# Two-layer network of feed-forward, RWKV, attention and gated linear recurrence mixers

A Trainium2 kernel in Tile, and a series of changes to it. Each change is traced through the code, then its result is given.

The kernel carries 512 tokens as two streams of 256 through two layers of feed-forward blocks and mixers, with each stream's residual kept in SBUF as `x0` or `x1`. `run` walks a job list: it loads each weight tile by DMA on the sync queue, splits it into two float32r parts on ScalarE and VectorE, and `mm3` multiplies with three matmuls into a PSUM bank. The normalisation scale is computed beside the matmuls by small generator tasks (`rstd`), and the mixers are tasks too; `fill` steps them between matmuls and a `("need", name)` entry runs one to its end. Tiles of one tag share its `bufs` slots. The framework records every access of a tile and adds the semaphore waits, so what orders two accesses is the order in which the code issues them.

## The inputs

The reference program's inputs, by name, type and shape:

~~~text
x: float32 [1, 512, 1024]
norm_g: float32 [2, 3, 1024]
ffn1_wg: float32 [2, 1024, 2816]
ffn1_wu: float32 [2, 1024, 2816]
ffn1_wd: float32 [2, 2816, 1024]
ffn2_wg: float32 [2, 1024, 2816]
ffn2_wu: float32 [2, 1024, 2816]
ffn2_wd: float32 [2, 2816, 1024]
ev_w_in: float32 [1, 1024, 3328]
ev_w_out: float32 [1, 1024, 1024]
rw_mu: float32 [1, 1792]
rw_w0: float32 [1, 512]
rw_w2: float32 [1, 64, 512]
rw_a0: float32 [1, 512]
rw_a2: float32 [1, 64, 512]
rw_g2: float32 [1, 128, 512]
rw_k_k: float32 [1, 512]
rw_k_a: float32 [1, 512]
rw_r_k: float32 [1, 8, 64]
rw_lnx_w: float32 [1, 512]
rw_lnx_b: float32 [1, 512]
od_w_in: float32 [1, 1024, 4096]
od_w_out: float32 [1, 1024, 1024]
hg_norm_w: float32 [1, 1024]
hg_lb_logits: float32 [2, 1024]
final_g: float32 [1024]
~~~

## The kernel

This version passes the check below. Parts that the changes do not touch are left out, as marked.

~~~python
from contextlib import ExitStack
import numpy as np
import concourse.bass as bass
import concourse.tile as tile
from concourse import mybir
F32 = mybir.dt.float32
F32R = mybir.dt.float32r
I32 = mybir.dt.int32
U8 = mybir.dt.uint8
AF = mybir.ActivationFunctionType
ALU = mybir.AluOpType
AX = mybir.AxisListType
PSUM = bass.MemoryType.PSUM
D = 1024
S = 512
KT = 8
FT = 22
N = 256
GRP = ((0, 4), (4, 8), (8, 12), (12, 16), (16, 19), (19, 22))
EXPM05 = 0.6065306597126334
EPS = 1e-6
LNX_EPS = 64e-5
AHEAD = 2
LOADS = 2
TICK = 2
BACK = 3.0
PAR = {}
_c = 0
for _n, _w in (("norm_g", 48), ("final_g", 8), ("rw_mu", 14), ("rw_w0", 4), ("rw_a0", 4),
               ("rw_k_k", 4), ("rw_k_a", 4), ("rw_r_k", 4), ("rw_lnx_w", 4), ("rw_lnx_b", 4),
               ("hg_norm_w", 8), ("hg_lb_logits", 16)):
    PAR[_n] = _c
    _c += _w
NPAR = _c
RLEV = (1, 2, 4, 8, 16, 32)
HLEV = (1, 2, 4, 8, 16, 32, 64)
CST = {}
_c = 0
for _n, _w in (("ident", 128), ("id64", 64), ("blk", 128), ("gmask", 128), ("reset", 128), ("dist", 512),
               ("sel", 2), ("ones", 1), ("qs", 4)):
    CST[_n] = (_c, _w)
    _c += _w
NCST = _c
NMR, NMH = 2 * len(RLEV), len(HLEV)
NMSK = NMR * 64 + NMH * 128
def _consts():
    p = np.arange(128)[:, None]
    c = np.arange(128)[None, :]
    c64 = c[:, :64]
    j = np.arange(512)[None, :] - 384
    s, t = p % 64, c % 64
    v = {"ident": p == c, "id64": s == c64, "blk": (p // 64) == (c // 64),
         "gmask": np.where(c < 64, s < t, s <= t), "reset": np.broadcast_to((c % 64) != 0, (128, 128)),
         "dist": np.where(p - j >= 0, p - j, 1e34), "sel": (p // 64) == np.arange(2)[None, :],
         "ones": p >= 0, "qs": -(2.0 ** (2 * np.arange(4)[None, :] + p // 64 + 1)) / 8}
    z = np.concatenate([np.asarray(v[n], np.float32) for n in CST], 1)
    m = []
    for b in RLEV:
        m.append(((s // (2 * b)) == (c64 // (2 * b))) & ((s // b) % 2 == 1) & ((c64 // b) % 2 == 0))
    for b in RLEV:
        m.append(((s // (2 * b)) == (c64 // (2 * b))) & ((s // b) % 2 == 0) & ((c64 // b) % 2 == 1))
    for b in HLEV:
        m.append(((p // (2 * b)) == (c // (2 * b))) & ((p // b) % 2 == 0) & ((c // b) % 2 == 1))
    return z, np.concatenate([np.asarray(x, np.float32) for x in m], 1)
class Clock:
    def __init__(self):
        self.free = {"pe": 0.0, "dve": 0.0, "act": 0.0, "pool": 0.0}
        self.chain, self.last = 0.0, None
    def start(self, t):
        self.chain, self.last = t, None
    def op(self, eng, cost):
        t = max(self.free[eng], self.chain + (0.0 if eng == self.last else 0.15))
        self.free[eng] = self.chain = t + cost
        self.last = eng
def _size(ap):
    n = 1
    for x in ap.shape[1:]:
        n *= x
    return n
class Eng:
    def __init__(self, eng, name, clock):
        self.eng, self.name, self.clock = eng, name, clock
    def __getattr__(self, attr):
        f = getattr(self.eng, attr)
        name, clock = self.name, self.clock
        def call(*args, **kw):
            n = _size(args[0])
            if name == "pe":
                w, x = args[1], args[2]
                m = _size(w)
                if kw.get("is_transpose") or attr == "transpose":
                    cost = 0.109
                elif w.dtype == F32R:
                    cost = max(_size(x) / 2400, 0.00084 * m) + 0.002
                else:
                    cost = 2 * max(2 * _size(x) / 2400, 0.00084 * m)
            elif name == "dve":
                r = {"reciprocal": 6.4, "tensor_copy": 0.6, "tensor_scalar": 0.7, "memset": 1.0}.get(attr, 1.045)
                cost = 0.065 + n * r / 1000
            elif name == "act":
                cost = 0.1 + n * 0.85 / 1000
            else:
                cost = 0.1 + n * 2.2 / 1000
            clock.op(name, cost)
            return f(*args, **kw)
        return call
class Task:
    def __init__(self, name, gen, deps, clock):
        self.name, self.gen, self.deps, self.ready, self.done = name, gen, deps, clock, False
class Stream:
    pass
class K:
    def __init__(self, tc, ctx, a):
# ... lines 114 to 117 left out
        self.v = Eng(nc.vector, "dve", self.clk)
        self.s = Eng(nc.scalar, "act", self.clk)
        self.g = Eng(nc.gpsimd, "pool", self.clk)
        self.mm = self.pe.matmul
        self.n = 0
        self.tasks, self.named, self.marks = [], {}, {}
        self.pending = None
        self.ticks = 0
        self.cp = ctx.enter_context(tc.tile_pool(name="const", bufs=1))
        self.wp = ctx.enter_context(tc.tile_pool(name="wts", bufs=1))
        self.hp = ctx.enter_context(tc.tile_pool(name="act", bufs=1))
        self.ppm = ctx.enter_context(tc.tile_pool(name="pmm", bufs=3, space=PSUM))
        self.ppx = ctx.enter_context(tc.tile_pool(name="pmx", bufs=5, space=PSUM))
        self.st = []
        for i in range(2):
            st = Stream()
            st.i = i
            st.x = self.t(self.cp, [128, KT, N], F32, f"x{i}", 1)
            st.acc = None
            st.hready = 0.0
            self.st.append(st)
        self.par = self.t(self.cp, [128, NPAR], F32, "par", 1)
        self.cst = self.t(self.cp, [128, NCST], F32, "cst", 1)
        self.msk = self.t(self.cp, [128, NMSK], U8, "msk", 1)
        for i in range(4):
            nc.sync.dma_start(self.st[0].x[:, 2 * i:2 * i + 2], a["x"][0][:, 2 * i:2 * i + 2])
        nc.sync.dma_start(self.par, a["par"])
        nc.sync.dma_start(self.cst, a["cst"])
        self.ident, self.id64, self.blk = self.c("ident"), self.c("id64"), self.c("blk")
        self.gmask, self.sel, self.ones = self.c("gmask"), self.c("sel"), self.c("ones")
    def late_consts(self):
        nc = self.nc
        nc.sync.dma_start(self.st[1].x, self.a["x"][1])
        for i in range(0, NMSK, 1024):
            n = min(1024, NMSK - i)
            m = self.t(self.wp, [128, n], F32, "wr", 1 + LOADS)
            nc.sync.dma_start(m, self.a["msk"][:, i:i + n])
            nc.gpsimd.tensor_copy(self.msk[:, i:i + n], m)
    def t(self, pool, shape, dtype, tag, bufs):
        self.n += 1
        return pool.tile(shape, dtype, tag=tag, name=f"{tag}_{self.n}", bufs=bufs)
    def bank(self, *shape):
        return self.t(self.ppx, [128, *shape], F32, "b", 5)
    def mbank(self, *shape):
        return self.t(self.ppm, [128, *shape], F32, "m", 3)
    def c(self, name):
        o, w = CST[name]
        return self.cst[:, o:o + w]
    def p(self, name, i, n=1):
        o = PAR[name] + i
        return self.par[:, o:o + n]
    def rmask(self, i):
        return self.msk[:, i * 64:i * 64 + 64].unsqueeze(1).to_broadcast([128, 4, 64])
    def hmask(self, i):
        o = NMR * 64 + i * 128
        return self.msk[:, o:o + 128].unsqueeze(1).to_broadcast([128, 4, 128])
    def spawn(self, name, gen, deps=()):
        t = Task(name, gen, [self.named[d] for d in deps], 0.0)
        self.named[name] = t
        self.tasks.append(t)
        return t
    def step(self, t):
        self.clk.start(t.ready)
        try:
            next(t.gen)
            t.ready = self.clk.chain
        except StopIteration:
            t.ready = self.clk.chain
            t.done = True
            self.tasks.remove(t)
    def eligible(self):
        r = []
        for t in self.tasks:
            if all(d.done for d in t.deps):
                if t.deps:
                    t.ready = max([t.ready] + [d.ready for d in t.deps])
                    t.deps = []
                r.append(t)
        return r
    def fill(self, until, most=1):
        clk = self.clk
        while most:
# ... lines 200 to 203 left out
            for t in self.eligible():
                if t.ready <= now:
                    self.step(t)
                    break
            else:
                return
    def need(self, name):
        t = self.named[name]
        while not t.done:
            r = self.eligible()
            assert r, (name, [x.name for x in self.tasks])
            self.step(min(r, key=lambda x: x.ready))
    def flush(self, between=None):
        gen, t = self.pending or (None, 0.0)
        self.pending = None
        while gen:
            self.clk.start(t)
            gen = next(gen, True) is None and gen
            t = self.clk.chain
            if between:
                between()
                between = None
        if between:
            between()
    def run(self, jobs):
        units = [j for j in jobs if j[0] == "job"]
        raws, ws = [], []
        def load(n):
            while len(raws) < min(n, len(units)):
                _, src, shape, _, _ = units[len(raws)]
                raw = self.t(self.wp, [128, *shape], F32, "wr", 1 + LOADS)
                self.nc.sync.dma_start(raw, src)
                raws.append(raw)
        def split_hi(n):
            load(n + 1 + LOADS)
            hi = self.t(self.wp, list(raws[n].shape), F32R, "wh", AHEAD + 1)
            self.clk.start(0.0)
            self.s.copy(hi, raws[n])
            return hi, self.clk.chain
        def split_lo(n, hi, t):
            self.clk.start(t)
            raw = raws[n]
            raws[n] = None
            lo = self.t(self.wp, list(raw.shape), F32R, "wl", AHEAD + 1)
            self.v.tensor_tensor(lo, raw, hi.bitcast(F32), op=ALU.subtract)
            ws.append((hi, lo, self.clk.chain))
        for i in range(min(AHEAD, len(units))):
            split_lo(i, *split_hi(i))
        ui = 0
        for j in jobs:
            if j[0] == "job":
                n = ui + AHEAD
                if n < len(units):
                    h = split_hi(n)
                    self.flush(lambda: split_lo(n, *h))
                else:
                    self.flush()
                hi, lo, t = ws[ui]
                ws[ui] = None
                ui += 1
                t = max(t, j[4]())
                self.fill(t)
                self.clk.start(t)
                ev = j[3]((hi, lo))
                if ev:
                    self.pending = ev(), self.clk.chain
            elif j[0] == "call":
                self.flush()
                j[1]()
            elif j[0] == "need":
                self.need(j[1])
        self.flush()
    def split(self, hi, lo, src):
        self.s.copy(hi, src)
        self.v.tensor_tensor(lo, src, hi.bitcast(F32), op=ALU.subtract)
    def mm3(self, out, w, x, first, last):
        self.mm(out, w[0], x[0], start=first, stop=False)
        self.mm(out, w[0], x[1], start=False, stop=False)
        self.mm(out, w[1], x[0], start=False, stop=last)
        self.ticks += 1
        if self.ticks % TICK == 0:
            c = self.clk.chain, self.clk.last
            self.fill(0.0)
            self.clk.chain, self.clk.last = c
    def rsqrt(self, x, w, tag="rqy"):
        v = self.v
        i = self.t(self.hp, [128, w], I32, "rqi", 4)
        y = self.t(self.hp, [128, w], F32, tag, 4)
        z = self.t(self.hp, [128, w], F32, "rqz", 4)
        v.tensor_single_scalar(i, x.bitcast(I32), 1, op=ALU.logical_shift_right)
        v.tensor_scalar(y.bitcast(I32), i, -1.0, float(0x5f3759df), op0=ALU.mult, op1=ALU.add)
        for _ in range(3):
            v.tensor_tensor(z, x, y, op=ALU.mult)
            v.scalar_tensor_tensor(z, z, -0.5, y, op0=ALU.mult, op1=ALU.mult)
            v.scalar_tensor_tensor(y, z, 1.5, y, op0=ALU.add, op1=ALU.mult)
        return y
    def squares(self, st, i):
        q = self.t(self.hp, [128, 2, N], F32, "tmp", 2)
        self.s.activation(q, st.x[:, 2 * i:2 * i + 2], AF.Square)
        if i == 0:
            st.acc = self.t(self.hp, [128, N], F32, "acc", 2)
            self.v.tensor_tensor(st.acc, q[:, 0], q[:, 1], op=ALU.add)
        else:
            for j in range(2):
                self.v.tensor_tensor(st.acc, st.acc, q[:, j], op=ALU.add)
    def planes(self, st):
        return tuple(self.t(self.hp, [128, KT, N], F32R, f"{n}{st.i}", 1) for n in ("hh", "hl"))
    def scaled(self, st, gi, i):
        if i == 0:
            st.h = self.planes(st)
        for k in (2 * i, 2 * i + 1):
            g = self.p("norm_g", gi * 8 + k)
            self.s.activation(st.h[0][:, k], st.x[:, k], AF.Copy, scale=g)
            self.v.scalar_tensor_tensor(st.h[1][:, k], st.x[:, k], g, st.h[0][:, k].bitcast(F32),
                                        op0=ALU.mult, op1=ALU.subtract)
        if i < 2:
            st.hready = self.clk.chain
    def rstd(self, st):
        ss = self.bank(2)
        for j in range(2):
            self.mm(ss[:, j:j + 1], st.acc[:, j * 128:(j + 1) * 128], self.ones, start=True, stop=True)
        ms = self.t(self.hp, [128, 2], F32, "ms2", 2)
        self.v.tensor_scalar(ms, ss, 1.0 / D, EPS, op0=ALU.mult, op1=ALU.add)
        st.r = self.rsqrt(ms, 2, f"r{st.i}")
        yield
        bc = self.bank(2, 128)
        for j in range(2):
            self.mm(bc[:, j], st.r[:, j:j + 1].to_broadcast([128, 128]), self.ident, start=True, stop=True)
        st.bc = self.t(self.hp, [128, N], F32, f"bc{st.i}", 1)
        self.s.copy(st.bc, bc.rearrange("p a b -> p (a b)"))
    def norm(self, st, name, last=False):
        def go():
            t = self.clk.chain
            self.spawn(name, self.final(st) if last else self.rstd(st)).ready = t
        return [("call", go)]
    def bc2(self, st):
        return st.bc.unsqueeze(1).to_broadcast([128, 2, N])
    def first(self, st):
        for i in range(4):
            self.scaled(st, 0, i)
            self.squares(st, i)
            yield
        yield from self.rstd(st)
    def final(self, st):
        yield from self.rstd(st)
        for i in range(4):
            f = self.t(self.hp, [128, 2, N], F32, "tmp", 2)
            for k in range(2):
                self.v.scalar_tensor_tensor(f[:, k], st.x[:, 2 * i + k], self.p("final_g", 2 * i + k), st.bc,
                                            op0=ALU.mult, op1=ALU.mult)
            self.nc.sync.dma_start(self.a["out"][st.i][:, 2 * i:2 * i + 2], f)
    def ffn(self, st, l, which, norm, nxt, then):
        a = self.a
        jobs = []
        gu, wd = a[f"f{which}gu"][l], a[f"f{which}d"][l]
        env = {}
        def gate(f):
            def go(w):
                env["o"] = o = self.mbank(2, N)
                for k in range(KT):
                    self.mm3(o[:, 0], (w[0][:, k], w[1][:, k]), (st.h[0][:, k], st.h[1][:, k]), k == 0, k == KT - 1)
            return go
        def up(f):
            def go(w):
                o = env["o"]
                for k in range(KT):
                    self.mm3(o[:, 1], (w[0][:, k], w[1][:, k]), (st.h[0][:, k], st.h[1][:, k]), k == 0, k == KT - 1)
                def ev():
                    self.v.tensor_tensor(o, o, self.bc2(st), op=ALU.mult)
                    u = self.t(self.hp, [128, N], F32, "tu", 2)
                    self.s.activation(u, o[:, 0], AF.Tanh, scale=0.5)
                    yield
                    self.v.scalar_tensor_tensor(u, u, 1.0, o[:, 0], op0=ALU.add, op1=ALU.mult)
                    self.v.scalar_tensor_tensor(u, u, 0.5, o[:, 1], op0=ALU.mult, op1=ALU.mult)
                    hl = env[f] = (self.t(self.hp, [128, N], F32R, "ah", 6), self.t(self.hp, [128, N], F32R, "al", 6))
                    self.split(*hl, u)
                return ev
            return go
        def down(i, f0, f1):
            def go(w):
# ... lines 384 to 388 left out
                def ev():
                    xs = st.x[:, 2 * i:2 * i + 2]
                    self.v.scalar_tensor_tensor(xs, o, 0.5, xs, op0=ALU.mult, op1=ALU.add)
                    yield
                    if f1 == FT:
                        if nxt is not None:
                            self.scaled(st, nxt, i)
                        self.squares(st, i)
                return ev
            return go
        def hr():
            return st.hready
        def r0():
            return 0.0
        def gus(f):
            for s, fn in ((0, gate), (1, up)):
                jobs.append(("job", gu[f, s].rearrange("p (k c) -> p k c", k=KT), (KT, 128), fn(f), hr))
                if f == 0 and s == 1:
                    jobs.append(("need", norm))
        nf = 0
        for gi, (f0, f1) in enumerate(GRP):
            upto = FT if gi >= len(GRP) - 2 else f1 + 1
            while nf < upto:
                gus(nf)
                nf += 1
            m = f1 - f0
            for i in range(4):
                src = wd[i][:, 2 * f0 * 128:2 * f1 * 128].rearrange("p (d k c) -> p d k c", d=2, k=m)
                jobs.append(("job", src, (2, m, 128), down(i, f0, f1), r0))
        return jobs + self.norm(st, then, nxt is None)
    def out_proj(self, st, wo, need, nxt, then):
        jobs = [("need", need)]
        env = {}
        def go(d):
            def f(w):
# ... lines 424 to 430 left out
                def ev():
                    xs = st.x[:, d - 1:d + 1]
                    self.v.tensor_tensor(xs, o, xs, op=ALU.add)
                    yield
                    self.squares(st, d // 2)
                return ev
            return f
        for d in range(KT):
            jobs.append(("job", wo[d].rearrange("p (k c) -> p k c", k=KT), (KT, 128), go(d), lambda: 0.0))
        jobs.append(("call", lambda: [self.scaled(st, nxt, i) for i in range(4)]))
        return jobs + self.norm(st, then)
    def block(self, st, w, o):
        for k in range(KT):
            self.mm3(o, (w[0][:, k], w[1][:, k]), (st.h[0][:, k], st.h[1][:, k]), k == 0, k == KT - 1)
    def rows(self, st, srcs, evac):
# ... lines 446 to 456 left out
                def ev():
                    for j in range(2):
                        evac(j, env["o"][j])
                        yield
                return ev if u == 3 else None
            return f
        for u in range(4):
            jobs.append(("job", srcs[u].rearrange("p (k c) -> p k c", k=2), (2, 512), go(u), lambda: st.hready))
        return jobs
    def setup0(self, pool):
        v, nc = self.v, self.nc
        a = self.a
        self.wa2 = self.t(pool, [128, 512], F32, "wa2", 1)
        nc.sync.dma_start(self.wa2, a["wa2"])
        self.g2 = self.t(pool, [128, 512], F32, "g2", 1)
        nc.sync.dma_start(self.g2, a["g2"])
        d = self.t(pool, [128, 14 + 16], F32, "der0", 1)
        self.clk.start(0.0)
        v.tensor_scalar(d[:, 0:14], self.p("rw_mu", 0, 14), -1.0, 1.0, op0=ALU.mult, op1=ALU.add)
        v.tensor_single_scalar(d[:, 14:18], self.p("rw_w0", 0, 4), 0.5, op=ALU.mult)
        v.tensor_single_scalar(d[:, 18:22], self.p("rw_a0", 0, 4), 0.5, op=ALU.mult)
        v.tensor_single_scalar(d[:, 22:26], self.p("rw_k_a", 0, 4), 0.5, op=ALU.mult)
        v.tensor_single_scalar(d[:, 26:30], self.p("rw_k_a", 0, 4), -0.5, op=ALU.mult)
        self.der0 = d
        self.Kt = self.t(pool, [128, 4, S], F32, "Kt", 1)
        self.V = self.t(pool, [128, 4, 512], F32, "V", 1)
        self.S0 = self.t(pool, [128, 4, 64], F32, "S0", 2)
        self.g.memset(self.S0, 0.0)
        self.carry = self.t(pool, [128, 14], F32, "carry", 2)
        self.g.memset(self.carry, 0.0)
        self.pool = pool
    def proj0(self, st, norm):
        a, half = self.a, st.i
        env = {}
        jobs = []
        def begin():
            pool = self.pool
            st.P = {c: self.t(pool, [128, 4, N], F32, "P" + c, 1) for c in "rkv"}
            st.P["lr"] = self.t(pool, [128, N], F32, "Plr", 1)
            st.P["g"] = self.t(pool, [128, N], F32, "Pg", 1)
            st.Q = self.t(pool, [128, 4, N], F32, "Q", 1)
            env["carry"] = self.t(pool, [128, 14], F32, "carry", 2)
        def go(b):
            def f(w):
                o = self.mbank(N)
                self.block(st, w, o)
                def ev():
# ... lines 504 to 514 left out
                    elif b < 18:
                        self.v.scalar_tensor_tensor(st.Q[:, b - 14], o, self.c("qs")[:, b - 14:b - 13], st.bc,
                                                    op0=ALU.mult, op1=ALU.mult)
                    else:
# ... lines 519 to 521 left out
            return f
        jobs.append(("call", begin))
        bl = lambda bs: [("job", a["ev_in"][b].rearrange("p (k c) -> p k c", k=KT), (KT, 128), go(b),
                          lambda: st.hready) for b in bs]
        jobs += bl([12]) + [("need", norm)] + bl([13, 4, 5, 6, 7, 0, 1, 2, 3, 8, 9, 10, 11])
        def mix():
            self.carry = env["carry"]
            st.y = self.planes(st)
            self.rwkv(st)
        jobs2 = bl(range(14, 22))
        vj = self.rows(st, a["ev_v"], lambda j, o: self.s.activation(self.V[:, half * 2 + j], o, AF.Copy,
                                                                   scale=st.r[:, j:j + 1]))
        jobs += vj + jobs2
        jobs.append(("call", mix))
        jobs.append(("call", lambda: self.spawn(f"moba{half}", self.moba(st))))
        return jobs
    def moba(self, st):
        pool, v, s, mm, half = self.pool, self.v, self.s, self.mm, st.i
        for qi in range(2):
            i = half * 2 + qi
            nk = (i + 1) * 128
            o0 = CST["dist"][0]
            dist = self.cst[:, o0 + 384 - 128 * i:o0 + 512]
            for pr in range(4):
                PTs = []
                for e in range(2):
# ... lines 548 to 552 left out
                    sm = self.t(pool, [128, 4], F32, "mst", 4)
                    v.tensor_tensor_reduce(pe, sb, dist, op0=ALU.add, op1=ALU.min, scale=2.0 ** -(hd + 1),
                                           scalar=3e38, accum_out=sm[:, 0:1])
                    s.activation(pe, pe, AF.Exp, scale=-1.0, bias=sm[:, 0:1], accum_out=sm[:, 1:2])
# ... lines 557 to 560 left out
                    for j in range(i + 1):
                        self.pe.transpose(pt[:, j], pe[:, j * 128:(j + 1) * 128], self.ident)
                    ps = self.t(pool, [128, i + 1, 128], F32, "mpt", 2)
                    s.copy(ps, pt)
# ... lines 565 to 575 left out
    def rwkv(self, st):
        h = st.i
        for q in (2 * h, 2 * h + 1):
            env = {}
            c0, c1 = 2 * q, 2 * q + 1
            self.spawn(f"fe{q}", self.rw_front(st, q, env), ([f"prep{c0 - 1}"] if q else []) + ([f"tail{q - 2}"] if q > 1 else []))
            for c in (c0, c1):
                self.spawn(f"prep{c}", self.rw_prep(st, c, env),
                           [f"fe{q}"] + ([f"prep{c - 1}"] if c else []) + ([f"chain{c - 2}"] if c > 1 else []))
                self.spawn(f"inv{c}", self.rw_inv(env, c), [f"prep{c}"])
                self.spawn(f"chain{c}", self.rw_chain(env, c), [f"inv{c}"] + ([f"chain{c - 1}"] if c else []))
            self.spawn(f"tail{q}", self.rw_tail(st, q, env), [f"chain{c1}"])
    def rw_front(self, st, q, env):
        pool, v, s, mm = self.pool, self.v, self.s, self.mm
# ... lines 590 to 592 left out
        def q4(tag, bufs=1):
            return self.t(pool, [128, 4, 128], F32, tag, bufs)
        def small(out, lhs, rhs):
            for p in range(4):
                mm(out[:, p], lhs(p), rhs, start=True, stop=True)
        lr, sg = P["lr"][:, sl], P["g"][:, sl]
        s.activation(lr[0:64], lr[0:64], AF.Tanh)
        s.activation(sg, sg, AF.Tanh, scale=0.5)
        v.tensor_scalar(sg, sg, 0.5, 0.5, op0=ALU.mult, op1=ALU.add)
        env["kk"] = kk = sq = q4("kk")
# ... lines 603 to 605 left out
        zw = self.bank(4, 128)
        small(zw, lambda p: self.wa2[0:64, p * 128:(p + 1) * 128], lr[0:64])
        L = q4("L")
        for p in range(4):
            s.activation(L[:, p], zw[:, p], AF.Tanh, scale=0.5, bias=der[:, 14 + p:15 + p])
        za = self.bank(4, 128)
        small(za, lambda p: self.wa2[64:128, p * 128:(p + 1) * 128], lr[64:128])
        at = q4("at")
        for p in range(4):
            s.activation(at[:, p], za[:, p], AF.Tanh, scale=0.5, bias=der[:, 18 + p:19 + p])
        ss = self.bank(8)
        for p in range(4):
# ... lines 618 to 643 left out
    def bcast(self, bc, rn):
        for p in range(4):
            for e in range(2):
                self.mm(bc[64 * e:64 * e + 64, p], rn[:, 2 * p + e:2 * p + e + 1].to_broadcast([128, 64]), self.ident,
                        start=True, stop=True)
    def rw_prep(self, st, c, env):
# ... lines 650 to 655 left out
        def p4(tag, w=64, bufs=1):
            return self.t(pool, [128, 4, w], F32, tag, bufs)
        AR = z["AR"] = self.t(pool, [128, 4, 2, 64], F32, "AR", 2)
        BK = self.t(pool, [128, 4, 2, 64], F32, "BK", 1)
# ... lines 660 to 671 left out
        SV = z["SV"] = [p4(f"SV{e}", 64, 2) for e in range(2)]
# ... lines 673 to 702 left out
        for p in range(4):
            for e in range(2):
                h = slice(64 * e, 64 * e + 64)
                mm(ab[h, p], Ga[h, e, p], self.id64[h], start=True, stop=True)
        v.copy_predicated(X, self.rmask(0), ab)
        for e in range(2):
            h = slice(64 * e, 64 * e + 64)
            v.copy_predicated(Xt[h], self.rmask(len(RLEV))[h], Ga[h, e])
    def rw_inv(self, env, c):
        pool, v, s, mm = self.pool, self.v, self.s, self.mm
# ... lines 713 to 715 left out
        for lv in range(1, len(RLEV)):
# ... lines 717 to 719 left out
            Z = self.t(pool, [128, 4, 64], F32, "Z", 2)
# ... lines 721 to 723 left out
            for p, e, h in he:
                mm(wt[h, p], Z[h, p], Xt[h, p], start=True, stop=True)
            if lv < len(RLEV) - 1:
                wb = self.bank(4, 64)
                for p, e, h in he:
                    mm(wb[h, p], Xt[h, p], Z[h, p], start=True, stop=True)
                v.copy_predicated(X, self.rmask(lv), wb)
            v.copy_predicated(Xt, self.rmask(len(RLEV) + lv), wt)
            yield
    def rw_chain(self, env, c):
# ... lines 734 to 741 left out
        U = self.t(pool, [128, 4, 64], F32, "U", 1)
# ... lines 743 to 765 left out
    def rw_tail(self, st, q, env):
        pool, v, s, mm = self.pool, self.v, self.s, self.mm
        yq = env["yq"]
        P = st.P
        sl = slice((q % 2) * 128, (q % 2) * 128 + 128)
        mb = self.bank(4, 128)
        mm(mb, self.blk, yq, start=True, stop=True)
        v.scalar_tensor_tensor(yq, mb, -1.0 / 64, yq, op0=ALU.mult, op1=ALU.add)
        sq, rk = P["r"][:, :, sl], P["k"][:, :, sl]
# ... lines 775 to 779 left out
        for p in range(4):
            mm(ss[:, 2 * p:2 * p + 2], sq[:, p], self.sel, start=True, stop=True)
        ms = self.t(pool, [128, 8], F32, "kms", 4)
        v.tensor_scalar(ms, ss, 1.0 / 64, LNX_EPS, op0=ALU.mult, op1=ALU.add)
        rn = self.rsqrt(ms, 8)
        bb = self.bank(4, 128)
        mm(bb, self.blk, rk, start=True, stop=True)
        v.tensor_tensor(rk, bb, P["v"][:, :, sl], op=ALU.mult)
        yield
# ... lines 789 to 800 left out
    def setup1(self, pool):
# ... lines 802 to 819 left out
        self.pool = pool
    def proj1(self, st, norm):
        a = self.a
        env = {}
        jobs = []
        def begin():
            st.R = {c: self.t(self.pool, [128, 8, N], F32, "R" + c, 1) for c in "qfkg"}
            st.RV = self.t(self.pool, [128, 2, 1024], F32, "RV", 1)
        def go(b):
            def f(w):
# ... lines 830 to 836 left out
                def ev():
# ... lines 838 to 843 left out
                    if b < 16:
                        th = self.t(self.hp, [128, 2, N], F32, "tmp", 2)
                        s.activation(th, o, AF.Tanh, scale=0.5)
                        for i in range(2):
                            c = j + i
# ... lines 849 to 852 left out
                    else:
                        s.activation(R["g"][:, j:j + 2], o, AF.Tanh, scale=0.5)
                return ev
            return f
        jobs.append(("call", begin))
        bl = lambda bs: [("job", a["od_in"][b].rearrange("p (k c) -> p k c", k=KT), (KT, 128), go(b),
                          lambda: st.hready) for b in bs]
        jobs += bl([8, 9]) + [("need", norm)] + bl(list(range(10, 16)) + list(range(8)))
        def lv():
            st.y = self.planes(st)
            for q in (2 * st.i, 2 * st.i + 1):
                e = {}
                self.spawn(f"lv{q}", self.hg_levels(st, q, e), [f"lv{q - 1}"] if q % 2 else [])
                self.spawn(f"hout{q}", self.hg_out(st, q, e), [f"lv{q}"] + ([f"hout{q - 1}"] if q else []))
        for gx in range(2):
            jobs += self.rows(st, a["od_v"][gx],
                              lambda j, o, gx=gx: self.s.activation(st.RV[:, j, gx * 512:(gx + 1) * 512], o, AF.Copy,
                                                                    scale=st.r[:, j:j + 1]))
        jobs += bl(range(16, 24))
        jobs.append(("call", lv))
        return jobs
    def hg_levels(self, st, q, env):
# ... lines 875 to 880 left out
        def score(hb):
            bk = self.bank(4, 128)
            for j in range(4):
                mm(bk[:, j], kk[:, hb * 4 + j], qq[:, hb * 4 + j], start=True, stop=True)
            return bk
        for hb in range(2):
            hs = slice(hb * 4, hb * 4 + 4)
            bk = score(hb)
            v.tensor_tensor(sc[:, hs], bk, self.ident.unsqueeze(1).to_broadcast([128, 4, 128]), op=ALU.mult)
            v.tensor_tensor(qq[:, hs], qq[:, hs], ff[:, hs], op=ALU.mult)
            yield
        for i, w in enumerate(HLEV):
            nb = 128 // (2 * w)
            def halves(x, hs):
                z = x[:, hs].rearrange("p h (m s t) -> p h m s t", s=2, t=w)
                return z[:, :, :, 0], z[:, :, :, 1]
# ... lines 897 to 913 left out
    def hg_out(self, st, q, env):
# ... lines 915 to 922 left out
        for hb in range(2):
            hs = slice(hb * 4, hb * 4 + 4)
            kb = self.bank(4, 128)
            for j in range(4):
                self.pe.transpose(kb[:, j], ke[:, hb * 4 + j], self.ident)
            kt = self.t(pool, [128, 4, 128], F32, "kt", 2)
            s.copy(kt, kb)
# ... lines 930 to 946 left out
        for h in range(8):
            mm(ss[:, h:h + 1], sq[:, h], self.ones, start=True, stop=True)
        ms = self.t(pool, [128, 8], F32, "kms", 4)
        v.tensor_scalar(ms, ss, 1.0 / 128, EPS, op0=ALU.mult, op1=ALU.add)
        rn = self.rsqrt(ms, 8)
        gt = sq
        v.tensor_scalar(gt, st.R["g"][:, :, sl], 0.5, 0.5, op0=ALU.mult, op1=ALU.add)
        yield
        for hb in range(2):
            bc = self.bank(4, 128)
            for j in range(4):
                h = hb * 4 + j
                mm(bc[:, j], rn[:, h:h + 1].to_broadcast([128, 128]), self.ident, start=True, stop=True)
            for j in range(4):
                h = hb * 4 + j
                v.scalar_tensor_tensor(ot[:, h], ot[:, h], self.p("hg_norm_w", h), bc[:, j],
                                       op0=ALU.mult, op1=ALU.mult)
            hs = slice(hb * 4, hb * 4 + 4)
            v.tensor_tensor(ot[:, hs], ot[:, hs], gt[:, hs], op=ALU.mult)
            self.split(st.y[0][:, hs, sl], st.y[1][:, hs, sl], ot[:, hs])
            yield
def _cut(jobs, n):
    at = [i for i, j in enumerate(jobs) if j[0] == "job"]
    i = at[n]
    return jobs[:i], jobs[i:]
def build(tc, a):
    with ExitStack() as ctx:
        k = K(tc, ctx, a)
        ctx.enter_context(tc.manual_schedule())
        A, B = k.st
        k.spawn("nA0", k.first(A))
        k.need("nA0")
        k.late_consts()
        p0 = tc.tile_pool(name="m0", bufs=1)
        p1 = tc.tile_pool(name="m1", bufs=1)
        call = lambda f: [("call", f)]
        st = {}
        for s, n in ((A, "A"), (B, "B")):
            t1, t3 = ("tail1", "hout1") if s is A else ("tail3", "hout3")
            st[n + "1"] = k.ffn(s, 0, 1, f"n{n}0", 1, f"n{n}1")
            st[n + "p"] = k.proj0(s, f"n{n}1")
            st[n + "o"] = k.out_proj(s, a["ev_out"], t1, 2, f"n{n}2")
            st[n + "2"] = k.ffn(s, 0, 2, f"n{n}2", 3, f"n{n}3")
            st[n + "3"] = k.ffn(s, 1, 1, f"n{n}3", 4, f"n{n}4")
            st[n + "q"] = k.proj1(s, f"n{n}4")
            st[n + "u"] = k.out_proj(s, a["od_out"], t3, 5, f"n{n}5")
            st[n + "4"] = k.ffn(s, 1, 2, f"n{n}5", None, f"n{n}6")
        bpa, bpb = _cut(st["Bp"], -8)
        a4a, a4b = _cut(st["A4"], 4)
        a4b, a4c = _cut(a4b, -8)
        jobs = call(lambda: k.spawn("nB0", k.first(B))) + st["A1"]
        jobs += call(lambda: k.setup0(p0.__enter__())) + st["Ap"]
        jobs += st["B1"]
        jobs += [("need", "tail1"), ("need", "moba0")] + bpa
        jobs += st["Ao"] + bpb + st["A2"]
        jobs += st["A3"]
        jobs += [("need", "moba1")] + st["Bo"] + call(lambda: p0.__exit__(None, None, None))
        jobs += call(lambda: k.setup1(p1.__enter__())) + st["Aq"]
        jobs += st["B2"] + st["B3"]
        jobs += st["Au"] + a4a + st["Bq"]
        jobs += a4b + st["Bu"] + a4c + st["B4"]
        jobs += [("need", "nB6"), ("need", "nA6")]
        jobs += call(lambda: p1.__exit__(None, None, None))
        k.run(jobs)
def _tiles(w):
    k, c = w.shape
    return np.ascontiguousarray(w.reshape(k // 128, 128, c // 128, 128).transpose(2, 1, 0, 3)
                                .reshape(c // 128, 128, k))
def _down(w):
    t = w.reshape(FT, 128, 4, 2, 128).transpose(2, 1, 3, 0, 4)
    return np.ascontiguousarray(np.concatenate([t[:, :, :, f0:f1].reshape(4, 128, -1) for f0, f1 in GRP], 2))
def _rows(w):
    return np.ascontiguousarray(w.reshape(4, 2, 128, 512).transpose(0, 2, 1, 3).reshape(4, 128, 1024))
def _cols(v):
    return np.ascontiguousarray(v.reshape(-1, 128).T)
def prep(i):
    i = {k: np.asarray(v) for k, v in i.items()}
    o = {"x": np.ascontiguousarray(i["x"][0].reshape(2, N, KT, 128).transpose(0, 3, 2, 1))}
    for f in (1, 2):
        o[f"f{f}gu"] = np.stack([np.stack([_tiles(i[f"ffn{f}_wg"][l]), _tiles(i[f"ffn{f}_wu"][l])], 1)
                                 for l in range(2)])
        o[f"f{f}d"] = np.stack([_down(i[f"ffn{f}_wd"][l]) for l in range(2)])
    ev, od = i["ev_w_in"][0], i["od_w_in"][0]
    o["ev_in"] = _tiles(ev[:, :2816])
    o["ev_v"] = _rows(ev[:, 2816:])
    o["od_in"] = _tiles(np.concatenate([od[:, :2048], od[:, 3072:]], 1))
    o["od_v"] = np.stack([_rows(od[:, 2048:2560]), _rows(od[:, 2560:3072])])
    o["ev_out"] = _tiles(i["ev_w_out"][0])
# ... lines 1035 to 1037 left out
    o["par"] = np.ascontiguousarray(np.concatenate([_cols(i[n]) for n in PAR], 1))
    o["cst"], o["msk"] = _consts()
    return o
ORDER = ("x", "f1gu", "f1d", "f2gu", "f2d", "ev_in", "ev_v", "od_in", "od_v", "ev_out", "od_out", "wa2",
         "g2", "par", "cst", "msk")
def kernel(**inputs):
    import concourse.bacc as bacc
    from concourse.bass_utils import run_bass_kernel_spmd
    h = prep(inputs)
    nc = bacc.Bacc("TRN2", target_bir_lowering=False, num_devices=1)
    a, arrays = {}, {}
    for n in ORDER:
        arrays[f"in_{n}"] = h[n]
        a[n] = nc.dram_tensor(f"in_{n}", h[n].shape, mybir.dt.from_np(h[n].dtype),
                              kind="ExternalInput").ap()
    a["out"] = nc.dram_tensor("out_t", (2, 128, KT, N), F32, kind="ExternalOutput").ap()
# ... lines 1054 to 1058 left out
~~~

## The check

Each version is built for the chip and then run in the instruction-level simulator with its race detector on. The run must end, and the outputs must be finite and agree with the reference within bounds. A version can fail by a data race (a PSUM bank conflict among them), a semaphore race, a deadlock, NaN or inf, wrong values, a read of memory that it has not written, or a refusal by the build. The simulator fills memory that was never written with NaN and refuses most reads of bytes that still belong to an earlier tile. Tile gives a tile its slot at its first write; tiles of one tag take their slots in the order in which the code first writes them, while other ready work may be reordered; a deadlock over slots is found when the kernel is built.

## Change 1, to the kernel above

~~~diff
--- before.py
+++ after.py
@@ -247,8 +247,20 @@
             lo = self.t(self.wp, list(raw.shape), F32R, "wl", AHEAD + 1)
             self.v.tensor_tensor(lo, raw, hi.bitcast(F32), op=ALU.subtract)
             ws.append((hi, lo, self.clk.chain))
-        for i in range(min(AHEAD, len(units))):
-            split_lo(i, *split_hi(i))
+        A, xa, nc = self.st[0], self.a["x"][0], self.nc
+        load(1)
+        for i in range(1, 4):
+            nc.sync.dma_start(A.x[:, 2 * i:2 * i + 2], xa[:, 2 * i:2 * i + 2])
+        load(2)
+        n = CST["dist"][0]
+        nc.sync.dma_start(self.cst[:, 0:n], self.a["cst"][:, 0:n])
+        self.scaled(A, 0, 0)
+        split_lo(0, *split_hi(0))
+        for i in range(1, 4):
+            self.scaled(A, 0, i)
+        split_lo(1, *split_hi(1))
+        for i in range(4):
+            self.squares(A, i)
         ui = 0
         for j in jobs:
             if j[0] == "job":
~~~

The change replaces the opening split loop of `run` with weight loads interleaved with DMAs into `A.x` and `cst[:, 0:n]`, both splits, and calls of `scaled` and `squares` for stream A. Two things are to be checked: whether the DMAs into `A.x` and `cst` are ordered after the reads made by `nA0`, and whether the new `hh0` and `hl0` planes obtain their single slots.

`__init__` loads all of `A.x` and `cst`, and `k.need("nA0")` runs `first(A)` to its end before `run` starts. Its readers of `A.x` are the instructions of `scaled` and the Square of `squares`; its readers of `cst` are the `rstd` matmuls on `self.ones` and `self.ident`. All are issued ahead of the new DMAs, so the DMAs into `A.x[:, 2:8]` and `cst[:, 0:576]` wait, as write-after-read, for those whose bytes they overwrite. No `down` has added to `A.x` yet, so the same values land again, and the second `scaled` waits for them.

`hh0` and `hl0` have one slot each. The first pair is touched only by the sixteen instructions of the four `scaled` calls in `first`; no matmul has read it, and `planes` rebinds `st.h`, so no later access exists. Both slots are released before `scaled(A, 0, 0)` writes. `gate` looks up `st.h` when it runs and reads the new pair. `squares` takes the second of two `acc` slots, and `st.r` and `st.bc` stay valid.

Verdict: it passes the check.

Result: the version passed the check.

## Change 2, to the kernel above

~~~diff
--- before.py
+++ after.py
@@ -139,20 +139,20 @@
         self.par = self.t(self.cp, [128, NPAR], F32, "par", 1)
         self.cst = self.t(self.cp, [128, NCST], F32, "cst", 1)
         self.msk = self.t(self.cp, [128, NMSK], U8, "msk", 1)
-        for i in range(4):
-            nc.sync.dma_start(self.st[0].x[:, 2 * i:2 * i + 2], a["x"][0][:, 2 * i:2 * i + 2])
+        nc.sync.dma_start(self.st[0].x[:, 0:2], a["x"][0][:, 0:2])
         nc.sync.dma_start(self.par, a["par"])
-        nc.sync.dma_start(self.cst, a["cst"])
         self.ident, self.id64, self.blk = self.c("ident"), self.c("id64"), self.c("blk")
         self.gmask, self.sel, self.ones = self.c("gmask"), self.c("sel"), self.c("ones")
-    def late_consts(self):
-        nc = self.nc
-        nc.sync.dma_start(self.st[1].x, self.a["x"][1])
-        for i in range(0, NMSK, 1024):
-            n = min(1024, NMSK - i)
-            m = self.t(self.wp, [128, n], F32, "wr", 1 + LOADS)
-            nc.sync.dma_start(m, self.a["msk"][:, i:i + n])
-            nc.gpsimd.tensor_copy(self.msk[:, i:i + n], m)
+    def loads(self):
+        nc, a = self.nc, self.a
+        nc.sync.dma_start(self.cst, a["cst"])
+        nc.sync.dma_start(self.st[1].x, a["x"][1])
+    def masks(self):
+        for i in range(0, NMSK, 512):
+            n = min(512, NMSK - i)
+            m = self.t(self.hp, [128, n], F32, "tmp", 2)
+            self.nc.sync.dma_start(m, self.a["msk"][:, i:i + n])
+            self.g.tensor_copy(self.msk[:, i:i + n], m)
     def t(self, pool, shape, dtype, tag, bufs):
         self.n += 1
         return pool.tile(shape, dtype, tag=tag, name=f"{tag}_{self.n}", bufs=bufs)
@@ -225,7 +225,7 @@
                 between = None
         if between:
             between()
-    def run(self, jobs):
+    def run(self, jobs, start):
         units = [j for j in jobs if j[0] == "job"]
         raws, ws = [], []
         def load(n):
@@ -247,6 +247,11 @@
             lo = self.t(self.wp, list(raw.shape), F32R, "wl", AHEAD + 1)
             self.v.tensor_tensor(lo, raw, hi.bitcast(F32), op=ALU.subtract)
             ws.append((hi, lo, self.clk.chain))
+        load(1)
+        for i in range(1, 4):
+            self.nc.sync.dma_start(self.st[0].x[:, 2 * i:2 * i + 2], self.a["x"][0][:, 2 * i:2 * i + 2])
+        load(1 + LOADS)
+        start()
         for i in range(min(AHEAD, len(units))):
             split_lo(i, *split_hi(i))
         ui = 0
@@ -342,8 +347,6 @@
         for i in range(4):
             self.scaled(st, 0, i)
             self.squares(st, i)
-            yield
-        yield from self.rstd(st)
     def final(self, st):
         yield from self.rstd(st)
         for i in range(4):
@@ -974,9 +977,6 @@
         k = K(tc, ctx, a)
         ctx.enter_context(tc.manual_schedule())
         A, B = k.st
-        k.spawn("nA0", k.first(A))
-        k.need("nA0")
-        k.late_consts()
         p0 = tc.tile_pool(name="m0", bufs=1)
         p1 = tc.tile_pool(name="m1", bufs=1)
         call = lambda f: [("call", f)]
@@ -994,7 +994,10 @@
         bpa, bpb = _cut(st["Bp"], -8)
         a4a, a4b = _cut(st["A4"], 4)
         a4b, a4c = _cut(a4b, -8)
-        jobs = call(lambda: k.spawn("nB0", k.first(B))) + st["A1"]
+        j0, j1 = _cut(st["A1"], 3)
+        j1, j2 = _cut(j1, 12)
+        jobs = k.norm(A, "nA0") + j0 + call(k.loads) + j1 + call(k.masks) + call(lambda: k.first(B))
+        jobs += k.norm(B, "nB0") + j2
         jobs += call(lambda: k.setup0(p0.__enter__())) + st["Ap"]
         jobs += st["B1"]
         jobs += [("need", "tail1"), ("need", "moba0")] + bpa
@@ -1007,7 +1010,7 @@
         jobs += a4b + st["Bu"] + a4c + st["B4"]
         jobs += [("need", "nB6"), ("need", "nA6")]
         jobs += call(lambda: p1.__exit__(None, None, None))
-        k.run(jobs)
+        k.run(jobs, lambda: k.first(A))
 def _tiles(w):
     k, c = w.shape
     return np.ascontiguousarray(w.reshape(k // 128, 128, c // 128, 128).transpose(2, 1, 0, 3)
~~~

The change moves the `cst` and second-stream loads into `loads`, moves the masks onto `tmp` tiles, and issues `first` and the `rstd` spawns around and within the first FFN's jobs. Two things are to be checked: whether the `tmp` slots are free each time `masks` and `squares` write them, and whether `cst` is written before `rstd`, as `nA0`, reads `self.ones` and `self.ident`.

The `tmp` tag has two slots. `squares` writes its tile with one Square and reads it with the adds of the same call. `masks` writes tiles of 512, 512, 512 and 128 columns by DMA, and the `tensor_copy` on the next line reads each one. Four tiles of stream A, four masks and four tiles of stream B therefore follow each other, and each tile's accessors are issued before the tile two places later needs its slot. The slots come free.

`__init__` no longer loads `cst`, and `run` adds no load of it; the only DMA into it is in `loads`. `_cut(st["A1"], 3)` cuts before the fourth job, so `j0` holds gate 0, up 0, `("need", "nA0")` and gate 1, and `call(k.loads)` stands after it. `need` returns only when `rstd` is done. The first matmul of `rstd` takes `self.ones`, which is column 128+64+128+128+128+512+2 = 1090 of `cst`.

No write of that column precedes the matmul, so there is nothing to wait for; the later DMA is ordered behind the read instead. The matmul reads unwritten bytes of `cst`.

Verdict: it reads memory that it has not written, or goes out of bounds.

Result: the version read memory that it had not written, or went out of bounds.

~~~text
RuntimeError: Attempt to read data for sbuf tensor cst_4_73 (id: 9) accessed memory that's uninitialized
~~~

## Change 3, on top of change 1

~~~diff
--- before.py
+++ after.py
@@ -36,8 +36,8 @@
 HLEV = (1, 2, 4, 8, 16, 32, 64)
 CST = {}
 _c = 0
-for _n, _w in (("ident", 128), ("id64", 64), ("blk", 128), ("gmask", 128), ("reset", 128), ("dist", 512),
-               ("sel", 2), ("ones", 1), ("qs", 4)):
+for _n, _w in (("ident", 128), ("id64", 64), ("blk", 128), ("gmask", 128), ("reset", 128), ("sel", 2),
+               ("ones", 1), ("qs", 4), ("dist", 512)):
     CST[_n] = (_c, _w)
     _c += _w
 NCST = _c
@@ -139,20 +139,21 @@
         self.par = self.t(self.cp, [128, NPAR], F32, "par", 1)
         self.cst = self.t(self.cp, [128, NCST], F32, "cst", 1)
         self.msk = self.t(self.cp, [128, NMSK], U8, "msk", 1)
-        for i in range(4):
-            nc.sync.dma_start(self.st[0].x[:, 2 * i:2 * i + 2], a["x"][0][:, 2 * i:2 * i + 2])
+        nc.sync.dma_start(self.st[0].x[:, 0:2], a["x"][0][:, 0:2])
         nc.sync.dma_start(self.par, a["par"])
-        nc.sync.dma_start(self.cst, a["cst"])
         self.ident, self.id64, self.blk = self.c("ident"), self.c("id64"), self.c("blk")
         self.gmask, self.sel, self.ones = self.c("gmask"), self.c("sel"), self.c("ones")
-    def late_consts(self):
-        nc = self.nc
-        nc.sync.dma_start(self.st[1].x, self.a["x"][1])
-        for i in range(0, NMSK, 1024):
-            n = min(1024, NMSK - i)
-            m = self.t(self.wp, [128, n], F32, "wr", 1 + LOADS)
-            nc.sync.dma_start(m, self.a["msk"][:, i:i + n])
-            nc.gpsimd.tensor_copy(self.msk[:, i:i + n], m)
+    def loads(self):
+        nc, a = self.nc, self.a
+        nc.sync.dma_start(self.st[1].x, a["x"][1])
+        n = CST["dist"][0]
+        nc.sync.dma_start(self.cst[:, n:], a["cst"][:, n:])
+    def masks(self):
+        for i in range(0, NMSK, 512):
+            n = min(512, NMSK - i)
+            m = self.t(self.hp, [128, n], F32, "tmp", 2)
+            self.nc.sync.dma_start(m, self.a["msk"][:, i:i + n])
+            self.g.tensor_copy(self.msk[:, i:i + n], m)
     def t(self, pool, shape, dtype, tag, bufs):
         self.n += 1
         return pool.tile(shape, dtype, tag=tag, name=f"{tag}_{self.n}", bufs=bufs)
@@ -354,8 +355,6 @@
         for i in range(4):
             self.scaled(st, 0, i)
             self.squares(st, i)
-            yield
-        yield from self.rstd(st)
     def final(self, st):
         yield from self.rstd(st)
         for i in range(4):
@@ -986,9 +985,6 @@
         k = K(tc, ctx, a)
         ctx.enter_context(tc.manual_schedule())
         A, B = k.st
-        k.spawn("nA0", k.first(A))
-        k.need("nA0")
-        k.late_consts()
         p0 = tc.tile_pool(name="m0", bufs=1)
         p1 = tc.tile_pool(name="m1", bufs=1)
         call = lambda f: [("call", f)]
@@ -1006,7 +1002,10 @@
         bpa, bpb = _cut(st["Bp"], -8)
         a4a, a4b = _cut(st["A4"], 4)
         a4b, a4c = _cut(a4b, -8)
-        jobs = call(lambda: k.spawn("nB0", k.first(B))) + st["A1"]
+        j0, j1 = _cut(st["A1"], 3)
+        j1, j2 = _cut(j1, 12)
+        jobs = k.norm(A, "nA0") + j0 + call(k.loads) + j1 + call(k.masks) + call(lambda: k.first(B))
+        jobs += k.norm(B, "nB0") + j2
         jobs += call(lambda: k.setup0(p0.__enter__())) + st["Ap"]
         jobs += st["B1"]
         jobs += [("need", "tail1"), ("need", "moba0")] + bpa
~~~

The change puts `dist` last in `CST`, splits the `cst` load between `run` and `loads`, builds the masks through `tmp`, and spawns both first norms from the job list. Two things are to be checked: whether `cst[:, 0:n]` holds every constant read before `loads` runs, and whether `masks` obtains its `tmp` slots and fills `msk` before `copy_predicated` reads it.

In the new order `sel` starts at column 576, `ones` is 578, `qs` starts at 579 and `dist` at 583, out of 1095. `_consts` concatenates `for n in CST`, so the host array has the same layout. `run` loads `cst[:, 0:583]` before its first job. `j0` holds gate 0, up 0, `("need", "nA0")` and gate 1, so `rstd` runs before `loads`; it reads column 578 and `ident` at columns 0 to 127, both already loaded. The rest, `dist`, is read in `moba`, which is spawned at the end of `Ap`, after `loads`.

`masks` writes four `tmp` tiles of 512, 512, 512 and 128 columns over two slots. The earlier `tmp` tiles belong to `squares(A, i)`, whose adds are issued in the same call; each mask tile is read by the `tensor_copy` on the next line. Every slot's last reader is thus issued before the slot is reused. The copies cover all 1664 columns of `msk`. The first `copy_predicated` belongs to a task that `mix` spawns in `Ap`, later in the list, and it waits for those copies. `loads` also brings `x1` in before `first(B)`.

Verdict: it passes the check.

Result: the version passed the check.

## Change 4, on top of change 3

~~~diff
--- before.py
+++ after.py
@@ -141,13 +141,15 @@
         self.msk = self.t(self.cp, [128, NMSK], U8, "msk", 1)
         nc.sync.dma_start(self.st[0].x[:, 0:2], a["x"][0][:, 0:2])
         nc.sync.dma_start(self.par, a["par"])
+        warm = self.t(self.cp, [128, 1], F32, "warm", 1)
+        self.g.memset(warm, 0.0)
+        self.s.activation(warm, warm, AF.Tanh)
         self.ident, self.id64, self.blk = self.c("ident"), self.c("id64"), self.c("blk")
         self.gmask, self.sel, self.ones = self.c("gmask"), self.c("sel"), self.c("ones")
     def loads(self):
         nc, a = self.nc, self.a
+        nc.sync.dma_start(self.cst, a["cst"])
         nc.sync.dma_start(self.st[1].x, a["x"][1])
-        n = CST["dist"][0]
-        nc.sync.dma_start(self.cst[:, n:], a["cst"][:, n:])
     def masks(self):
         for i in range(0, NMSK, 512):
             n = min(512, NMSK - i)
~~~

The change adds a `warm` tile that is set to zero and passed through one Tanh, and makes `loads` fetch all of `cst` ahead of the second stream's `x`. Two things are to be checked: whether the Tanh on `warm` is ordered after its `memset`, and whether the full `cst` load is ordered against earlier accesses of the columns that `run` already loaded.

`self.g.memset(warm, 0.0)` runs on GpSimd and `self.s.activation(warm, warm, AF.Tanh)` on ScalarE. Both name the same tile, and the `memset` is issued first, so the read waits on its semaphore. The Tanh is elementwise over one column, in place, and nothing else touches `warm`.

`run` has already loaded `cst[:, 0:583]`, since `dist` is last. `("need", "nA0")` in `j0` precedes `call(k.loads)`, so the matmuls of that `rstd` on `ones` (column 578) and `ident` are issued before the full load. The Trainium skill's page "DMA: Bandwidth & Descriptors" states that sharing a queue does not order two DMAs. Here the recorded overlap adds the waits: the full load waits for the first load and for those matmuls.

Those matmuls depend only on instructions issued earlier, so the wait closes no circle. The source is the same `a["cst"]`, so columns 0 to 582 receive the values they held and 583 to 1094 receive `dist`. Later readers, such as `rstd(B)` and the mixer tasks, wait for the full load.

Verdict: it passes the check.

Result: the version passed the check.

## Change 5, on top of change 3

~~~diff
--- before.py
+++ after.py
@@ -36,8 +36,8 @@
 HLEV = (1, 2, 4, 8, 16, 32, 64)
 CST = {}
 _c = 0
-for _n, _w in (("ident", 128), ("id64", 64), ("blk", 128), ("gmask", 128), ("reset", 128), ("sel", 2),
-               ("ones", 1), ("qs", 4), ("dist", 512)):
+for _n, _w in (("ident", 128), ("id64", 64), ("blk", 128), ("gmask", 128), ("reset", 128), ("dist", 512),
+               ("sel", 2), ("ones", 1), ("qs", 4)):
     CST[_n] = (_c, _w)
     _c += _w
 NCST = _c
@@ -141,6 +141,9 @@
         self.msk = self.t(self.cp, [128, NMSK], U8, "msk", 1)
         nc.sync.dma_start(self.st[0].x[:, 0:2], a["x"][0][:, 0:2])
         nc.sync.dma_start(self.par, a["par"])
+        warm = self.t(self.cp, [128, 1], F32, "warm", 1)
+        self.g.memset(warm, 0.0)
+        self.s.activation(warm, warm, AF.Tanh)
         self.ident, self.id64, self.blk = self.c("ident"), self.c("id64"), self.c("blk")
         self.gmask, self.sel, self.ones = self.c("gmask"), self.c("sel"), self.c("ones")
     def loads(self):
~~~

The change places `dist` ahead of `sel`, `ones` and `qs` in `CST`, and adds a `warm` tile that is zeroed and passed through one Tanh in `__init__`. Two things are to be checked: whether the `cst` columns behind `self.ones` are written before `rstd`, as `nA0`, reads them, and whether the Tanh on `warm` is ordered after its `memset`.

With `dist` back in the sixth place, `CST["dist"][0]` is 128+64+128+128+128 = 576. The load in `run`, `self.cst[:, 0:n]`, therefore writes columns 0 to 575: `ident`, `id64`, `blk`, `gmask` and `reset`. `dist` covers 576 to 1087, `sel` 1088 and 1089, `ones` 1090 and `qs` 1091 to 1094. All of these are left to the DMA of `self.cst[:, n:]` in `loads`.

`j0` holds gate 0, up 0, `("need", "nA0")` and gate 1, and `call(k.loads)` follows it. `need` steps `rstd` until it is done, and its first matmul is `self.mm(ss[:, j:j + 1], ..., self.ones, ...)`. That reads column 1090, for which no write has been issued. Dependency tracking can only place the later DMA behind this read. The matmul meets unwritten bytes of `cst`.

The Tanh on `warm` is harmless: the `memset` on GpSimd is issued first on the same tile, and the activation waits for it.

Verdict: it reads memory that it has not written, or goes out of bounds.

Result: the version read memory that it had not written, or went out of bounds.

~~~text
RuntimeError: Attempt to read data for sbuf tensor cst_4_73 (id: 9) accessed memory that's uninitialized
~~~
